# A change to a kernel

A Trainium2 kernel in Tile for eight cores. Each change is traced through the code before it is run; then its result is given, and at the end why.

## The inputs

From the reference program:

~~~python
D_MODEL = 1024
BATCH = 1
SEQ = 1024
DEPTH = 1
CHUNK = 64
EPS = 1e-6
RWKV_HEAD = 64
RWKV_HEADS = 8
RWKV_WIDTH = RWKV_HEADS * RWKV_HEAD
DECAY_LORA = 64
ICLR_LORA = 64
GATE_LORA = 128
GN_EPS = 64e-5
MLSTM_HEADS = 4
MLSTM_DK = 64
MLSTM_DV = 128
MLSTM_QK = MLSTM_HEADS * MLSTM_DK
MLSTM_WIDTH = MLSTM_HEADS * MLSTM_DV
CONV_WIDTH = 4
GATE_SOFTCAP = 15.0
MIX_WIDTH = RWKV_WIDTH + MLSTM_WIDTH
RWKV_COLS = 3 * RWKV_WIDTH + DECAY_LORA + ICLR_LORA + GATE_LORA
MLSTM_COLS = 2 * MLSTM_QK + 2 * MLSTM_WIDTH + 2 * MLSTM_HEADS
IN_COLS = RWKV_COLS + MLSTM_COLS
N_GROUPS = 4
EXPERTS_PER_GROUP = 8
N_EXPERTS = N_GROUPS * EXPERTS_PER_GROUP
TOP_K = 2
D_EXPERT = 256
kernel_name = 'hybrid_rwkv7_mlstm_hmoe_block'
~~~

The reference program's inputs, by name, type and shape, before any split over the cores:

~~~text
x: bfloat16 [1, 1024, 1024]
c: bfloat16 [1, 1024]
ada_w: bfloat16 [1, 1024, 6144]
ada_b: bfloat16 [1, 6144]
mix_norm_w: bfloat16 [1, 1024]
w_in: bfloat16 [1, 1024, 3336]
rwkv_mu: bfloat16 [1, 1792]
rwkv_w0: bfloat16 [1, 512]
rwkv_w_up: bfloat16 [1, 64, 512]
rwkv_a0: bfloat16 [1, 512]
rwkv_a_up: bfloat16 [1, 64, 512]
rwkv_g_up: bfloat16 [1, 128, 512]
rwkv_k_k: bfloat16 [1, 512]
rwkv_k_a: bfloat16 [1, 512]
rwkv_r_k: bfloat16 [1, 8, 64]
rwkv_gn_w: bfloat16 [1, 512]
rwkv_gn_b: bfloat16 [1, 512]
mlstm_conv_w: bfloat16 [1, 4, 512]
mlstm_conv_b: bfloat16 [1, 512]
mlstm_i_b: bfloat16 [1, 4]
mlstm_f_b: bfloat16 [1, 4]
mlstm_hn_w: bfloat16 [1, 512]
w_out: bfloat16 [1, 1024, 1024]
ffn_norm_w: bfloat16 [1, 1024]
moe_w_group: bfloat16 [1, 1024, 4]
moe_b_group: bfloat16 [1, 4]
moe_w_router: bfloat16 [1, 1024, 32]
moe_b_router: bfloat16 [1, 32]
moe_w_gate: bfloat16 [1, 32, 1024, 256]
moe_w_up: bfloat16 [1, 32, 1024, 256]
moe_w_down: bfloat16 [1, 32, 256, 1024]
final_norm_w: bfloat16 [1024]
~~~

## The kernel

This version passes the check below. Parts that the changes do not touch are left out, as marked.

~~~python
import concourse.bass as bass
from concourse import mybir
F32 = mybir.dt.float32
BF = mybir.dt.bfloat16
I32 = mybir.dt.uint32
FH = mybir.dt.float16
ALU = mybir.AluOpType
AF = mybir.ActivationFunctionType
AX = mybir.AxisListType
ALL = ("core_a", "core_b", "hbm")
GROUPS = [list(range(8))]
DECAY_C = 0.6065306597126334
# ... lines 13 to 39 left out
def kernel(tc, ins, outs):
# ... lines 41 to 44 left out
    V, A, G, T, SP = nc.vector, nc.scalar, nc.gpsimd, nc.tensor, nc.sync
# ... lines 46 to 49 left out
    with tc.sbuf_pool(name="const", bufs=1) as cp, tc.sbuf_pool(name="mid", bufs=1) as mp, \
# ... lines 51 to 53 left out
        def ps(dt=F32, n=512):
            return pp.tile([128, n], dt, name="psb", tag="psb")
        pfill = pfp.tile([128, 512], F32, name="pfill", tag="pfill")
        def fill(n):
            for _ in range(n):
                T.matmul(pfill[:], lhsT=onesb[:], rhs=rmask[:], start=True, stop=True)
        def ct(shape, dt=F32, name=None, pool=cp):
            return pool.tile(shape, dt, name=name, tag=name)
# ... lines 62 to 64 left out
        ap_ = sA.__enter__()
# ... lines 66 to 69 left out
        A.activation(out=warm[:, 1:2], in_=warm[:, 0:1], func=AF.Tanh)
# ... lines 71 to 79 left out
        A.dma_start(out=xt[:], in_=ins["x"][0, bass.ds(pid * 128, 128), :])
        for i, n in enumerate(("mix_norm_w", "ffn_norm_w")):
            A.dma_start(out=prA[8 * i:8 + 8 * i, :], in_=rows(ins[n][0]))
        A.dma_start(out=prA[16:22, :], in_=rows(ins["ada_b"][0]))
        wrows = ct([128, 3336], BF, "wrows", ae_)
        SP.dma_start(out=wrows[:], in_=ins["w_in"][0, bass.ds(pid * 128, 128), :])
        wl = ct([128, 8, 256], BF, "wl", ap_)
# ... lines 87 to 116 left out
        ident = ct([128, 128], F32, "ident")
        G.memset(ident[:], 0.0)
        G.affine_select(out=ident[:], in_=ident[:], pattern=[[-1, 128]], compare_op=ALU.not_equal,
                        fill=1.0, base=0, channel_multiplier=1)
        identb = ct([128, 128], BF, "identb")
        V.tensor_copy(out=identb[:], in_=ident[:])
        ones = ct([128, 128], F32, "ones")
        V.memset(ones[:], 1.0)
# ... lines 125 to 131 left out
        G.affine_select(out=mstr[:, 0, :], in_=bdo[:], pattern=[[1, 128]], compare_op=ALU.is_gt,
                        fill=0.0, base=0, channel_multiplier=-1)
        G.affine_select(out=mstr[:, 1, :], in_=bdo[:], pattern=[[1, 128]], compare_op=ALU.is_ge,
                        fill=0.0, base=0, channel_multiplier=-1)
# ... lines 136 to 138 left out
        V.tensor_copy(out=ident16[:], in_=ident[:])
# ... lines 140 to 142 left out
        for li, b in enumerate(levs):
# ... lines 144 to 146 left out
            G.affine_select(out=v[:, :, 1, :], in_=o[:, :, 1, :], pattern=[[-2 * b, n2], [0, b]],
                            compare_op=ALU.is_ge, fill=0.0, base=0, channel_multiplier=1)
            G.affine_select(out=v[:, :, 1, :], in_=v[:, :, 1, :], pattern=[[2 * b, n2], [0, b]],
                            compare_op=ALU.is_ge, fill=0.0, base=b - 1, channel_multiplier=-1)
        cneg = ct([128, 4, 128], BF, "cneg")
        G.memset(cneg[:], 0.0)
        G.affine_select(out=cneg[:], in_=cneg[:], pattern=[[0, 4], [1, 128]], compare_op=ALU.is_ge,
                        fill=-1e30, base=0, channel_multiplier=-1)
        selb = ct([72, 8, 128], BF, "selb")
        G.memset(selb[:], 0.0)
        for i in range(3):
            G.affine_select(out=selb[32 * i:32 * i + 8], in_=selb[32 * i:32 * i + 8], pattern=[[-1, 8], [0, 128]],
                            compare_op=ALU.not_equal, fill=1.0, base=0, channel_multiplier=1)
# ... lines 160 to 163 left out
        for q in range(2):
            V.tensor_copy(out=id64[64 * q:64 * q + 64, :], in_=ident[64 * q:64 * q + 64, 64 * q:64 * q + 64])
# ... lines 166 to 168 left out
        G.affine_select(out=utri[:], in_=onesb[:], pattern=[[1, 128]], compare_op=ALU.is_gt, fill=0.0, base=0,
                        channel_multiplier=-1)
        iot = ct([128, 128], FH, "iot")
        G.iota(out=iot[:], pattern=[[1, 128]], base=0, channel_multiplier=0, allow_small_or_imprecise_dtypes=True)
        tid = ct([128, 8], F32, "tid")
        G.iota(out=tid[:], pattern=[[128, 8]], base=0, channel_multiplier=1, allow_small_or_imprecise_dtypes=True)
        spare = ct([128, 1], F32, "spare")
        G.iota(out=spare[:], pattern=[[0, 1]], base=1024, channel_multiplier=1, allow_small_or_imprecise_dtypes=True)
        xTo = ct([128, 8, 128], BF, "xTo", ae_)
        xT = ct([128, 8, 1024], BF, "xT", ap_)
        rbo = ct([128, 128], F32, "rbo", ae_)
        rb = ct([128, 1024], F32, "rb", ap_)
        def rstd_of(src, tagp, n, eps, width, mp=None):
# ... lines 182 to 186 left out
            G.tensor_tensor(out=r[:], in0=ss[:], in1=mhalf[:, 0:1], op=ALU.pow)
            return r
        def x_T(R):
            pt = pp.tile([128, 1024], BF, name="psb", tag="psb")
            for j in range(8):
                T.transpose(pt[:, 128 * j:128 * j + 128],
                            xt[:, 128 * j:128 * j + 128] if R < 0 else xall[:, R, 128 * j:128 * j + 128], identb[:])
            pv = pt[:, :].rearrange("p (j t) -> p j t", j=8)
            dst = xTo[:] if R < 0 else xT[:, :, 128 * R:128 * R + 128]
            if R % 2 == 0 or R == 5:
                V.tensor_copy(out=dst, in_=pv)
            else:
                A.copy(out=dst, in_=pv)
        pA = pp.tile([128, 64], BF, name="psb", tag="psb")
        T.transpose(pA[:, 0:8], prC[:], identb[0:8, 0:8])
        cc = ct([128, 8], F32, "cc")
        V.tensor_copy(out=cc[:], in_=pA[:, 0:8])
        sg = ct([128, 8], F32, "sg")
        A.activation(out=sg[:], in_=cc[:], func=AF.Tanh, scale=0.5)
        sc = ct([128, 8], F32, "sc")
        V.tensor_scalar(out=sg[:], in0=sg[:], scalar1=0.5, scalar2=0.5, op0=ALU.mult, op1=ALU.add)
        V.tensor_mul(out=sc[:], in0=sg[:], in1=cc[:])
        def split3(dst, src, tagp):
            V.tensor_copy(out=dst[:, :, 0], in_=src)
            d1 = ct([128, 8], F32, tagp + "d1")
            V.tensor_tensor(out=d1[:], in0=src, in1=dst[:, :, 0], op=ALU.subtract)
            V.tensor_copy(out=dst[:, :, 1], in_=d1[:])
            V.tensor_tensor(out=dst[:, :, 2], in0=d1[:], in1=dst[:, :, 1], op=ALU.subtract)
        sc3 = ct([128, 8, 3], BF, "sc3")
        split3(sc3, sc[:], "sc")
        x_T(-1)
        r1 = rstd_of(xt[:], "r1", 1024.0, 1e-6, 1024, ae_)
        pA = pp.tile([128, 64], BF, name="psb", tag="psb")
        T.transpose(pA[:, 0:22], prA[:], identb[0:22, 0:22])
        pcA = ct([128, 22], F32, "pcA")
        V.tensor_copy(out=pcA[:], in_=pA[:, 0:22])
        pmc = ps()
        pmv = pmc[:, 0:36].rearrange("p (h i c) -> p h i c", h=2, c=3)
        for h in range(2):
            for i in range(6):
                for j in range(4 * h, 4 * h + 4):
                    T.matmul(pmv[:, h, i, :], lhsT=adaw[:, j, 128 * i:128 * i + 128], rhs=sc3[:, j, :],
                             start=(j == 4 * h), stop=(j == 4 * h + 3))
        RW = 1792
        wsend = ct([128, 8, 514], BF, "wsend", ae_)
        v8 = lambda c0: wrows[:, c0:c0 + 512].rearrange("p (s f) -> p s f", s=8)
        wse = wsend[:].rearrange("p (h two) f -> p h two f", two=2)
        V.tensor_copy(out=wsend[:, :, 0:64], in_=v8(0))
        V.tensor_copy(out=wsend[:, :, 64:128], in_=v8(512))
        A.copy(out=wsend[:, :, 128:192], in_=v8(1024))
        A.copy(out=wsend[:, :, 192:256], in_=v8(RW + 1024))
        h4 = lambda c0, n: wrows[:, c0:c0 + 4 * n].rearrange("p (h f) -> p h f", h=4)
        for two in range(2):
            V.tensor_copy(out=wse[:, :, two, 256:320], in_=h4(RW, 64))
            V.tensor_copy(out=wse[:, :, two, 320:384], in_=h4(RW + 256, 64))
            V.tensor_copy(out=wse[:, :, two, 512:514],
                          in_=wrows[:, RW + 1536:RW + 1544].rearrange("p (g h) -> p h g", g=2))
        vm4 = h4(RW + 512, 128)
        A.copy(out=wse[:, :, 0, 384:512], in_=vm4)
        V.tensor_copy(out=wse[:, :, 1, 384:448], in_=vm4[:, :, 64:128])
        modm = ct([128, 7], F32, "modm")
        V.tensor_reduce(out=modm[:, 0:6], in_=pmv.rearrange("p h i c -> p i h c"), axis=AX.XY, op=ALU.add)
        V.tensor_tensor(out=modm[:, 0:6], in0=modm[:, 0:6], in1=pcA[:, 16:22], op=ALU.add)
        V.tensor_copy(out=modm[:, 6:7], in_=r1[:])
        mod = ct([128, 8, 7], F32, "mod")
        exchange(tc, mod[:], modm[:], repeat="R p f -> S p R f")
        V.tensor_copy(out=wse[:, :, 1, 448:512], in_=vm4[:, :, 0:64])
        wrecv = ct([128, 8, 514], BF, "wrecv", ap_)
        exchange(tc, wrecv[:], wsend[:], stream="b", rearrange="R p S f -> S p R f")
        load_x()
        wr = ct([128, 8, 36], BF, "wr")
        SP.dma_start(out=wr[:, :, 0:4], in_=ins["moe_w_group"][0].rearrange("(j p) c -> p j c", p=128))
        SP.dma_start(out=wr[:, :, 4:36], in_=ins["moe_w_router"][0].rearrange("(j p) c -> p j c", p=128))
        brow = ct([128, 36], BF, "brow")
        SP.dma_start(out=brow[:, 0:4], in_=ins["moe_b_group"][0:1, :].to_broadcast([128, 4]))
        SP.dma_start(out=brow[:, 4:36], in_=ins["moe_b_router"][0:1, :].to_broadcast([128, 32]))
        fwb = ct([128, 1024], BF, "fwb")
        SP.dma_start(out=fwb[:], in_=ins["final_norm_w"][:].unsqueeze(0).to_broadcast([128, 1024]))
        part = dp.tile([1152, 1024], BF, name="part")
        dg = ct([128, 8, 128], F32, "dg", ap_)
        V.tensor_scalar(out=dg[:, 0, :], in0=ident[:], scalar1=r1[:], scalar2=None, op0=ALU.mult)
        pt = ps()
        T.matmul(pt[:, 0:128], lhsT=ones[:], rhs=dg[:, 0, :], start=True, stop=True)
# ... lines 270 to 276 stand in the diff
        aT = ct([128, 2, 8], F32, "aT")
        for i, off in ((0, 8), (1, 32)):
            V.scalar_tensor_tensor(out=aT[:, i, :], in0=modf[:, off:off + 8], scalar=1.0, in1=pcA[:, 8 * i:8 + 8 * i],
                                   op0=ALU.add, op1=ALU.mult)
        sh3 = ct([128, 8, 3], BF, "sh3")
        split3(sh3, modf[:, 0:8], "sh")
        whi = ct([128, 8, 770], BF, "whi", ap_)
        wlo = ct([128, 8, 770], FH, "wlo", ap_)
        def split_w(src, s0, c0, n, js=range(8)):
            for j in js:
                A.activation(out=whi[:, j, c0:c0 + n], in_=src[:, j, s0:s0 + n], func=AF.Copy, scale=aT[:, 0, j:j + 1])
                V.scalar_tensor_tensor(out=wlo[:, j, c0:c0 + n], in0=src[:, j, s0:s0 + n], scalar=aT[:, 0, j:j + 1],
                                       in1=whi[:, j, c0:c0 + n], op0=ALU.mult, op1=ALU.subtract)
        split_w(wl, 0, 514, 256)
        pbB = ps()
# ... lines 292 to 302 stand in the diff
        split_w(wrecv, 0, 0, 128)
        for i in range(2):
            p_ = ps()
            for j in range(8):
                for (w_, st, sp_) in ((whi, j == 0, False), (wlo, False, j == 7)):
# ... lines 308 to 313 stand in the diff
        pad = {n: ct([128, 513], F32, "pad" + n, mp) for n in "rkv"}
        oraw = ct([128, 1024], F32, "oraw", mp)
        qraw = ct([128, 1027], F32, "qraw", mp)
        VG = ct([128, 8, 130], F32, "VG", mp)
        def proj(c0, hh):
            p_ = ps()
            for j in range(8):
                for (w_, st, sp_) in ((whi, j == 0, False), (wlo, False, j == 7)):
                    T.matmul(p_[:], lhsT=w_[:, j, c0:c0 + 128], rhs=xT[:, j, 512 * hh:512 * hh + 512], start=st, stop=sp_)
            return p_
        def fold(p_, base, t, hh):
            V.tensor_tensor(out=t[64 * hh:64 * hh + 64, 1:513], in0=p_[base:base + 64, :],
                            in1=rb[base:base + 64, 512 * hh:512 * hh + 512], op=ALU.mult)
        def edge(t, i):
            V.tensor_copy(out=t[0:64, 0:1], in_=nfb[0:64, i:i + 1])
            V.tensor_copy(out=t[64:128, 0:1], in_=t[0:64, 512:513])
        def proj_vo():
            for hh in range(2):
                p_ = proj(128, hh)
                fold(p_, 0, pad["v"], hh)
                V.tensor_tensor(out=oraw[64:128, 512 * hh:512 * hh + 512], in0=p_[64:128, :],
                                in1=rb[64:128, 512 * hh:512 * hh + 512], op=ALU.mult)
                yield
            edge(pad["v"], 2)
        def proj_qk():
            for hh in range(2):
                p_ = proj(256, hh)
                V.tensor_tensor(out=qraw[:, 3 + 512 * hh:515 + 512 * hh], in0=p_[:], in1=rb[:, 512 * hh:512 * hh + 512],
                                op=ALU.mult)
                yield
            V.tensor_copy(out=qraw[:, 0:3], in_=nfb[:, 4:5].to_broadcast([128, 3]))
        def proj_vm():
            for R in range(8):
                p_ = ps()
                for j in range(8):
                    for (w_, st, sp_) in ((whi, j == 0, False), (wlo, False, j == 7)):
                        T.matmul(p_[:, 0:130], lhsT=xT[:, j, 128 * R:128 * R + 128], rhs=w_[:, j, 384:514], start=st, stop=sp_)
                V.scalar_tensor_tensor(out=VG[:, R, :], in0=p_[:, 0:130], scalar=mod[:, R, 6:7], in1=vmb[:],
                                       op0=ALU.mult, op1=ALU.add)
                yield
        def misc_a():
            zb = mp.tile([128, 1024], BF, name="zb", tag="ysend")
            V.tensor_copy(out=zb[0:1, 0:1], in_=lrecv[0:1, 0, 0, 0:1])
            G.memset(zb[:], 0.0)
            G.dma_start(out=part[:, :].rearrange("(r p) f -> p r f", p=128), in_=zb[:].unsqueeze(1).to_broadcast([128, 9, 1024]))
            wout = ct([128, 8, 1024], BF, "wout")
            for q in (0, 64):
                V.tensor_copy(out=wout[q:q + 1, 0, 0:1], in_=lrecv[q:q + 1, 0, 0, 0:1])
            for half in range(2):
                G.dma_start(out=wout[64 * half:64 * half + 64, :, :],
                             in_=ins["w_out"][0, 512 * half:512 * half + 512, :].rearrange("(r p) d -> p r d", p=64))
            return wout
        def misc_b():
            mrw = ct([128, 4, 8], F32, "mrw")
            V.tensor_copy(out=mrw[:, 0, :], in_=modf[:, 16:24])
            V.tensor_copy(out=mrw[:, 1, :], in_=aT[:, 1, :])
            V.tensor_copy(out=mrw[:, 2, :], in_=modf[:, 24:32])
            V.tensor_copy(out=mrw[:, 3, :], in_=modf[:, 40:48])
            pmr = ps()
            T.transpose(pmr[0:32, 0:128], mrw[:].rearrange("p a j -> p (a j)"), ident[:])
            mrt = ct([32, 128], F32, "mrt", ap_)
            A.copy(out=mrt[:], in_=pmr[0:32, 0:128])
            mdr = dp.tile([4, 1024], F32, name="mdr")
            SP.dma_start(out=mdr[:, :].rearrange("a (j p) -> (a j) p", p=128), in_=mrt[:])
            return mrw, mdr
        def late_rows():
            gm = mp.tile([128, 2, 1024], F32, name="rowgm", tag="lrecv")
            shr = mp.tile([128, 1024], F32, name="rowsh", tag="oraw")
            gfr = mp.tile([128, 1024], F32, name="rowgf", tag="qraw")
            SP.dma_start(out=gm[:], in_=mdr[0:2, :].unsqueeze(0).to_broadcast([128, 2, 1024]))
            SP.dma_start(out=shr[:], in_=mdr[2:3, :].to_broadcast([128, 1024]))
            SP.dma_start(out=gfr[:], in_=mdr[3:4, :].to_broadcast([128, 1024]))
            return gm, shr, gfr
        def router_rows():
            wr32 = ct([128, 8, 36], F32, "wr32")
            wra = ct([128, 8, 36], F32, "wra")
            V.tensor_copy(out=wr32[:], in_=wr[:])
            V.tensor_tensor(out=wra[:], in0=wr32[:], in1=aT[:, 1, :].unsqueeze(2).to_broadcast([128, 8, 36]), op=ALU.mult)
            pl = ps()
            for j in range(8):
# ... lines 394 to 403 left out
        SHARE = {"PTe": "at", "Pe": "bt", "Qe": "kt", "Qh": "bh", "P2": "kh", "Q2": "sq", "RHS": "lw", "SA": "lg", "DT32": "qsg", "UW": "shtmpf", "qtm": "shtmpf", "rkp": "sq", "PT": "sig", "WM": "cs",
                 "X": "csp", "D": "rn", "DT": "kkn", "AT16": "eGm", "yr": "eG", "kw": "kr", "yc0": "rr", "yc1": "km"}
# ... lines 406 to 409 left out
        def shift(t, i, name):
            o = xt_([128, 512], name)
            tm = pools[-1].tile([128, 512], F32, name="shtmp", tag="shtmp", bufs=2)
            A.activation(out=tm[:], in_=t[:, 1:513], func=AF.Identity, scale=om(i), bias=fb[:, i:i + 1])
# ... lines 414 to 427 left out
        idb = ident[:].unsqueeze(1).to_broadcast([128, 8, 128])
        id16b = ident16[:].unsqueeze(1).to_broadcast([128, 8, 128])
        def rw_prep():
# ... lines 431 to 435 left out
            for hf in range(2):
                sl = slice(512 * hf, 512 * hf + 512)
                op = slice(64 * hf, 64 * hf + 64)
# ... lines 439 to 474 left out
        def rw_prep2():
# ... lines 476 to 502 left out
            for q in range(2):
                for hf in range(2):
                    V.tensor_copy(out=eC[64 * q:64 * q + 64, 4 * hf:4 * hf + 4], in_=c8(eG)[64 * hf:64 * hf + 64, q::2, 63])
# ... lines 506 to 516 left out
        def rw_main():
# ... lines 518 to 522 left out
            for b in (0, 4, 1, 5, 2, 6, 3, 7):
                hf, k = b // 4, b % 4
                P_ = slice(64 * hf, 64 * hf + 64)
# ... lines 526 to 533 left out
                for i, srct in enumerate((KR[P_, k, 0, :], bh[P_, C_], kh[P_, C_], vr[P_, C_])):
                    T.transpose(p3[:, 64 * i:64 * i + 64], srct, ident[P_, P_])
                A.copy(out=TM[:, b].rearrange("p i c -> p (i c)"), in_=p3[:, 0:256])
# ... lines 537 to 542 left out
            X = xt_([128, 8, 128], "X", FH)
# ... lines 544 to 551 left out
            A.copy(out=D[:].rearrange("p b t -> p (b t)"), in_=pd0[:])
# ... lines 553 to 558 left out
            for lv in range(1, 6):
# ... lines 560 to 562 left out
                if lv < 5:
                    LTn = pools[-1].tile([128, 8, 128], FH, name="LT", tag="LT", bufs=2)
                    (V if lv == 1 else G).tensor_tensor(out=LTn[:], in0=AT16[:], in1=lmb(lv + 1), op=ALU.mult)
                else:
                    G.tensor_copy(out=DT32[:].rearrange("p a (k h b) -> p (a k) h b", h=2, b=b_)[:, :, 0, :],
                                  in_=DT[:].rearrange("p a (k h b) -> p (a k) h b", h=2, b=b_)[:, :, 0, :])
                for q in range(2):
# ... lines 570 to 573 left out
                    A.copy(out=fl(X, q), in_=px[:])
# ... lines 575 to 578 left out
                for q in range(2):
# ... lines 580 to 582 left out
                    if lv < 5:
                        for i, b in enumerate(bs):
                            T.matmul(pd[:, 64 * i:64 * i + 64], lhsT=DT[:, b], rhs=half(X[:, b], 0), start=True, stop=True)
                    for i, b in enumerate(bs):
                        T.matmul(pd[:, 256 + 64 * i:320 + 64 * i], lhsT=X[:, b], rhs=half(DT[:, b], 1), start=True, stop=True)
# ... lines 588 to 597 left out
            for q in range(2):
# ... lines 599 to 602 left out
                A.copy(out=fl(SA, q), in_=px[:])
# ... lines 604 to 643 left out
            A.copy(out=Qe[O_], in_=b3(pq_)[O_])
# ... lines 645 to 655 left out
            for q in range(2):
                h_, s_ = slice(64 * q, 64 * q + 64), slice(4 * q, 4 * q + 4)
                A.copy(out=P2[h_, s_], in_=b3(p2a)[h_, s_])
                V.tensor_copy(out=Q2[h_, s_], in_=b3(p2b)[h_, s_])
            for q in range(2):
                h_, s_ = slice(64 * q, 64 * q + 64), slice(4 * q, 4 * q + 4)
                V.tensor_tensor(out=PTe[h_, s_], in0=dEe[h_, s_], in1=b3(pr_)[h_, s_], op=ALU.add)
                A.copy(out=Qh[h_, s_], in_=Qe[O_, s_])
# ... lines 664 to 722 left out
        def ml_prep():
            qk = xt_([128, 1024], "qk")
            A.activation(out=qk[:], in_=qraw[:, 3:1027], func=AF.Identity, scale=cvw[:, 3:4], bias=cvb[:, 1:2])
            qsg = xt_([128, 1024], "qsg")
            qtm = xt_([128, 1024], "qtm")
            for d in (1, 2, 3):
                tm = (qsg, qtm, qsg)[d - 1]
                A.activation(out=tm[:], in_=qraw[:, 3 - d:1027 - d], func=AF.Copy, scale=cvw[:, 3 - d:4 - d])
                G.tensor_tensor(out=qk[:], in0=qk[:], in1=tm[:], op=ALU.add)
                yield
            A.activation(out=qtm[:], in_=qk[:], func=AF.Tanh, scale=0.5)
            G.tensor_tensor(out=qtm[:], in0=qtm[:], in1=qk[:], op=ALU.mult)
            yield
            G.tensor_tensor(out=qk[:], in0=qtm[:], in1=qk[:], op=ALU.add)
# ... lines 737 to 739 left out
            A.copy(out=kq[:].rearrange("p c t -> p (c t)"), in_=qk[64:128])
            S_["q8"], S_["kq"] = q8, kq
            yield
        def ml_gates():
            gp = ps()
            for g_ in range(2):
                T.transpose(gp[0:8, 128 * g_:128 * g_ + 128], VG[:, :, 128 + g_], ident[:])
# ... lines 747 to 754 left out
        def ml_osg():
            osg = S_["osg"] = xt_([128, 1024], "osg")
            A.activation(out=osg[64:128], in_=oraw[64:128, :], func=AF.Tanh, bias=fbh[64:128, :], scale=0.5)
            G.tensor_scalar(out=osg[64:128], in0=osg[64:128], scalar1=1.0, scalar2=None, op0=ALU.add)
# ... lines 759 to 761 left out
        def ml_main():
# ... lines 763 to 768 left out
            V.tensor_tensor_scan(out=gb[:, 0, :], data0=ones[0:8, :], data1=lf[:], initial=0.0, op0=ALU.mult, op1=ALU.add)
# ... lines 770 to 772 left out
            for i in range(2):
                T.matmul(pr[0:1, 8 * i:8 * i + 8], lhsT=gb[:, i, 127:128], rhs=ident[0:8, 0:8], start=True, stop=True)
# ... lines 775 to 785 left out
            for i in range(2):
                T.matmul(pc[0:8, i:i + 1], lhsT=grow[:, 2 + i, :], rhs=ones[0:1, 0:1], start=True, stop=True)
            T.matmul(pc[0:64, 8:16], lhsT=ones[0:1, 0:64], rhs=cwr[:], start=True, stop=True)
# ... lines 789 to 810 left out
                    V.tensor_tensor(out=g2[:], in0=g2[:], in1=gp3[32 * i:32 * i + 8], op=ALU.subtract)
            grx = xt_([72, 8, 128], "grx", BF)
            V.tensor_tensor(out=grx[:], in0=selb[:], in1=gp3[:, 0, :].unsqueeze(1).to_broadcast([72, 8, 128]), op=ALU.mult)
            pq = ps()
            for i in range(3):
                T.transpose(pq[:, 8 * i:8 * i + 8], gq[:, 1 + i, :], ident[0:8, 0:8])
            gT = xt_([128, 3, 8], "gT")
            A.activation(out=gT[:].rearrange("p a c -> p (a c)"), in_=pq[:, 0:24], func=AF.Exp)
            yield
            ex = xt_([128, 8, 128], "ex")
            for q in range(2):
                pe = ps()
                T.matmul(pe[:], lhsT=onesb[0:72, :], rhs=grx[:, 4 * q:4 * q + 4, :].rearrange("p c t -> p (c t)"), start=True, stop=False)
                T.matmul(pe[:], lhsT=gp3[:, 1, :], rhs=selb[:, 4 * q:4 * q + 4, :].rearrange("p c t -> p (c t)"), start=False, stop=False)
                T.matmul(pe[:], lhsT=identb[:], rhs=cneg[:].rearrange("p c t -> p (c t)"), start=False, stop=True)
                A.activation(out=ex[:, 4 * q:4 * q + 4].rearrange("p c t -> p (c t)"), in_=pe[:], func=AF.Exp)
                yield
            q8, kq = S_["q8"], S_["kq"]
            kw = xt_([128, 8, 64], "kw")
            pk = ps()
            for c in range(8):
                T.transpose(pk[:, 64 * c:64 * c + 64], kq[:, c, :], ident[0:64, 0:64])
            V.tensor_tensor(out=kw[:], in0=pk[:].rearrange("p (c k) -> p c k", k=64),
                            in1=gT[:, 0, :].unsqueeze(2).to_broadcast([128, 8, 64]), op=ALU.mult)
            yield
            for q in range(2):
                p2 = ps()
                for i in range(4):
                    T.matmul(p2[:, 128 * i:128 * i + 128], lhsT=kq[:, 4 * q + i, :], rhs=q8[:, 4 * q + i, :], start=True, stop=True)
                V.tensor_tensor(out=ex[:, 4 * q:4 * q + 4].rearrange("p c t -> p (c t)"),
                                in0=ex[:, 4 * q:4 * q + 4].rearrange("p c t -> p (c t)"), in1=p2[:], op=ALU.mult)
                yield
            CN = xt_([64, 9, 129], "CN")
            V.memset(CN[:, 0, :], 0.0)
            num = xt_([128, 8, 129], "num")
            msc = xt_([128, 6, 8], "msc")
            jk = xt_([128, 128], "jk", BF)
            def upd(c):
                p4 = ps()
                T.matmul(p4[0:64, 0:129], lhsT=kw[:, c, :], rhs=VG[:, c, 0:129], start=True, stop=True)
                V.scalar_tensor_tensor(out=CN[:, c + 1, :], in0=CN[:, c, :], scalar=cw[:, c:c + 1], in1=p4[0:64, 0:129],
                                       op0=ALU.mult, op1=ALU.add)
            def outp(c):
                p5 = ps()
                T.matmul(p5[:, 0:129], lhsT=ex[:, c, :], rhs=VG[:, c, 0:129], start=True, stop=True)
                T.matmul(p5[:, 256:385], lhsT=q8[:, c, :], rhs=CN[:, c, :], start=True, stop=True)
                A.copy(out=num[:, c, :], in_=p5[:, 0:129])
                V.scalar_tensor_tensor(out=num[:, c, :], in0=p5[:, 256:385], scalar=gT[:, 2, c:c + 1], in1=num[:, c, :],
                                       op0=ALU.mult, op1=ALU.add)
                A.activation(out=jk[:], in_=num[:, c, 0:128], func=AF.Square, accum_out=msc[:, 1, c:c + 1])
            S_["num"], S_["msc"] = num, msc
            def fin(q):
                s_ = slice(4 * q, 4 * q + 4)
                V.tensor_scalar(out=msc[:, 2, s_], in0=num[:, s_, 128], scalar1=-1.0, scalar2=None, op0=ALU.mult)
                V.tensor_tensor(out=msc[:, 0, s_], in0=num[:, s_, 128], in1=msc[:, 2, s_], op=ALU.max)
                V.tensor_tensor(out=msc[:, 0, s_], in0=msc[:, 0, s_], in1=gT[:, 1, s_], op=ALU.max)
                V.reciprocal(out=msc[:, 2, s_], in_=msc[:, 0, s_])
                V.tensor_mul(out=msc[:, 3, s_], in0=msc[:, 1, s_], in1=msc[:, 2, s_])
                V.tensor_mul(out=msc[:, 3, s_], in0=msc[:, 3, s_], in1=msc[:, 2, s_])
            for c in range(7):
                upd(c)
                yield
            for c in range(8):
                outp(c)
                if c % 4 == 3:
                    fin(c // 4)
                yield
        def weave(*gens):
            gens = list(gens)
            while gens:
                for g in list(gens):
                    try:
                        next(g)
                    except StopIteration:
                        gens.remove(g)
        def chain(g1, g2, n):
            yield from g1
            for _ in range(n):
                yield next(g2, None)
        def run(g, n=100):
# ... lines 891 to 896 stand in the diff
        pcol = ct([128, 18], F32, "pcol")
        V.tensor_copy(out=pcol[:], in_=pP[:, 0:18])
        pom = ct([128, 18], F32, "pom")
        V.tensor_scalar(out=pom[:], in0=pcol[:], scalar1=-1.0, scalar2=1.0, op0=ALU.mult, op1=ALU.add)
        col = lambda i: pcol[:, i:i + 1]
        om = lambda i: pom[:, i:i + 1]
        w0, a0, k_k, k_a, r_k, gn_w, gn_b, hn_w = (col(i) for i in range(3, 11))
        cvw = pcol[:, 13:18]
        ph = ct([128, 18], F32, "ph")
        V.tensor_scalar(out=ph[:], in0=pcol[:], scalar1=0.5, scalar2=None, op0=ALU.mult)
        w0h, a0h, kah, hnh = (ph[:, i:i + 1] for i in (3, 4, 6, 10))
        kao = ct([128, 1], F32, "kao")
        V.tensor_scalar(out=kao[:], in0=kah, scalar1=-1.0, scalar2=1.0, op0=ALU.mult, op1=ALU.add)
        ifb = ct([8, 2], F32, "ifb")
        V.tensor_scalar(out=ifb[:], in0=ifb_b[:], scalar1=1.0 / 15.0, scalar2=None, op0=ALU.mult)
        wa = ct([128, 64], F32, "wa")
# ... lines 913 to 933 stand in the diff
        fold(prk[1], 0, pad["r"], 1)
# ... lines 935 to 970 stand in the diff
        run(pvo, 1)
        wout = misc_a()
        run(rp, 1)
        run(rp2, 1)
        split_w(wrecv, 256, 256, 128)
        run(pvo)
        run(rp2, 1)
        run(rp, 1)
        run(pqk)
        run(rp)
        ml_osg()
        mlp = ml_prep()
        run(pvm, 4)
        run(mlp, 2)
        run(pvm)
        run(mlp, 1)
        ml_gates()
        run(mlp, 1)
        ml_ln()
        mrw, mdr = misc_b()
        sA.__exit__(None, None, None)
        mx2 = tc.sbuf_pool(name="mix2", bufs=1, reuse_waits="tile", side="right")
        pools.append(mx2.__enter__())
        run(rp2)
        mlg = ml_main()
        rwm = rw_main()
        def ml_gt():
            lg = shift_full(lrecv[:, :, 1, :], 12, "lg")
            lgf = S_["lgf"] = lg[:].rearrange("p r t -> p (r t)")
            A.activation(out=lgf, in_=lgf, func=AF.Tanh, scale=0.5)
            G.tensor_scalar(out=lgf, in0=lgf, scalar1=0.5, scalar2=0.5, op0=ALU.mult, op1=ALU.add)
            for _ in range(4):
                yield
            pgt = ps()
            for hf in range(2):
                T.matmul(pgt[64 * hf:64 * hf + 64, :], lhsT=gu[:], rhs=S_["lgf"][:, 512 * hf:512 * hf + 512], start=True, stop=True)
            gt = S_["gt"] = xt_([128, 512], "gt")
            A.copy(out=gt[:], in_=pgt[:])
            yield
        rowgm, shr, gfr = late_rows()
        ysend = ct([128, 8, 128], F32, "ysend", mp)
        run(rwm, 9)
        run(mlg, 1)
        mgt = ml_gt()
        run(mgt, 1)
        for _ in range(10):
            next(rwm, None)
            next(mlp, None)
            next(mgt, None)
            next(mlg, None)
        for _ in range(3):
            next(rwm, None)
            next(mlg, None)
            next(mlg, None)
        for _ in range(3):
            next(rwm, None)
            next(mlg, None)
            next(mlg, None)
        def assemble(q):
            gt, bon, osg, yb, mv, num, msc = (S_[n] for n in ("gt", "bon", "osg", "yb", "mv", "num", "msc"))
            grs = S_["grs%d" % q]
            osv = osg[:].rearrange("p (b t) -> p b t", t=128)
            P_ = slice(64 * q, 64 * q + 64)
            p1 = ps()
            for k in range(4):
                b = 4 * q + k
                yn = pools[-1].tile([128, 128], F32, name="yn", tag="yn", bufs=4)
                V.tensor_scalar(out=yn[:, 0:64], in0=yb[q][:, 64 * k:64 * k + 64], scalar1=mv[:, b, 0:1], scalar2=grs[:, k:k + 1],
                                op0=ALU.subtract, op1=ALU.mult)
                A.activation(out=yn[:, 64:128], in_=num[:, b, 0:64], func=AF.Copy, scale=msc[:, 5, b:b + 1])
                T.transpose(p1[:, 128 * k:128 * k + 128], yn[:], ident[:])
            yc = xt_([64, 512], "yc%d" % q)
            A.activation(out=yc[:], in_=p1[0:64, :], func=AF.Identity, scale=gn_w[0:64, :], bias=gn_b[0:64, :])
            V.scalar_tensor_tensor(out=ysend[64:128, 4 * q:4 * q + 4, :], in0=p1[64:128, :].rearrange("p (b t) -> p b t", t=128),
                                   scalar=hnh[64:128, :], in1=osv[64:128, 4 * q:4 * q + 4, :], op0=ALU.mult, op1=ALU.mult)
            V.tensor_tensor(out=yc[:], in0=yc[:], in1=bon[P_, :], op=ALU.add)
            V.tensor_tensor(out=ysend[0:64, 4 * q:4 * q + 4, :].rearrange("p b t -> p (b t)"), in0=yc[:], in1=gt[P_, :], op=ALU.mult)
        rch = rw_chain()
        for _ in range(8):
            next(rch, None)
            next(mlg, None)
        run(mlg)
        A.activation(out=warm[:, 1:2], in_=ones[0:1, 0:1], func=AF.Sqrt)
# ... lines 1054 to 1068 left out
        exchange(tc, yrecv[:], ysend[:], rearrange="R p S f -> S p R f")
        wra, lrow = router_rows()
        fill(8)
        yhi = ct([128, 8, 128], BF, "yhi", lp_)
        ylo = ct([128, 8, 128], FH, "ylo", lp_)
        A.copy(out=yhi[:], in_=yrecv[:])
        V.tensor_tensor(out=ylo[:], in0=yrecv[:], in1=yhi[:], op=ALU.subtract)
        V.tensor_copy(out=wgu[0:1, :, 0, 0:1], in_=yrecv[0:1, 0:4, 0:1])
        V.tensor_copy(out=wgu[0:1, :, 0, 256:257], in_=yrecv[0:1, 0:4, 0:1])
        V.tensor_copy(out=wdn[0:1, :, 0, 0:1], in_=yrecv[0:1, 0:4, 0:1])
# ... lines 1079 to 1086 left out
        for hh in range(2):
            pt = ps()
            for r in range(8):
                for (yx, st, sp_) in ((yhi, r == 0, False), (ylo, False, r == 7)):
                    T.matmul(pt[:], lhsT=yx[:, r, :], rhs=wout[:, r, 512 * hh:512 * hh + 512], start=st, stop=sp_)
            sl = slice(512 * hh, 512 * hh + 512)
            V.tensor_tensor(out=xm[:, sl], in0=rowgm[:, 0, sl], in1=pt[:], op=ALU.mult)
            V.tensor_tensor(out=xm[:, sl], in0=xm[:, sl], in1=xt[:, sl], op=ALU.add)
            A.activation(out=jnk[:, sl], in_=xm[:, sl], func=AF.Square, accum_out=ss2[:, hh:hh + 1])
            pt = ps()
            for q in range(4):
                T.transpose(pt[:, 128 * q:128 * q + 128], xm[:, 512 * hh + 128 * q:512 * hh + 128 * q + 128], ident[:])
            V.tensor_copy(out=xmT[:, 4 * hh:4 * hh + 2].rearrange("p j t -> p (j t)"), in_=pt[:, 0:256])
            A.copy(out=xmT[:, 4 * hh + 2:4 * hh + 4].rearrange("p j t -> p (j t)"), in_=pt[:, 256:512])
        def rstd2(ss, n):
            V.tensor_tensor(out=ss[:, 2:3], in0=ss[:, 0:1], in1=ss[:, 1:2], op=ALU.add)
            V.tensor_scalar(out=ss[:, 2:3], in0=ss[:, 2:3], scalar1=1.0 / 1024.0, scalar2=1e-6, op0=ALU.mult, op1=ALU.add)
            G.tensor_tensor(out=ss[:, 3:4], in0=ss[:, 2:3], in1=mhalf[:, 0:1], op=ALU.pow)
# ... lines 1105 to 1110 left out
        V.scalar_tensor_tensor(out=lgt[:], in0=pl[:, 0:36], scalar=r2, in1=lrow[:], op0=ALU.mult, op1=ALU.add)
        htok = ct([128, 1024], BF, "htok", lp_)
        V.scalar_tensor_tensor(out=jnk[:], in0=xm[:], scalar=r2, in1=rowgm[:, 1, :], op0=ALU.mult, op1=ALU.mult)
        V.tensor_tensor(out=htok[:], in0=jnk[:], in1=shr[:], op=ALU.add)
        hall = dp.tile([1024, 1024], BF, name="hall")
        exchange(tc, hall[:], htok[:], repeat="R p f -> S (R p) f")
        gmx = ct([128, 4], F32, "gmx")
        V.tensor_reduce(out=gmx[:, 0:1], in_=lgt[:, 0:4], axis=AX.X, op=ALU.max)
        V.tensor_scalar(out=gmx[:, 1:2], in0=gmx[:, 0:1], scalar1=-1.0, scalar2=None, op0=ALU.mult)
        gex = ct([128, 4], F32, "gex")
        A.activation(out=gex[:], in_=lgt[:, 0:4], func=AF.Exp, bias=gmx[:, 1:2], accum_out=gmx[:, 2:3])
        V.reciprocal(out=gmx[:, 3:4], in_=gmx[:, 2:3])
        goh = ct([128, 4], F32, "goh")
        V.tensor_scalar(out=goh[:], in0=lgt[:, 0:4], scalar1=gmx[:, 0:1], scalar2=None, op0=ALU.is_equal)
        gcum = ct([128, 4], F32, "gcum")
        V.tensor_tensor_scan(out=gcum[:], data0=ones[:, 0:4], data1=goh[:], initial=0.0, op0=ALU.mult, op1=ALU.add)
        V.tensor_scalar(out=gcum[:], in0=gcum[:], scalar1=1.0, scalar2=None, op0=ALU.is_equal)
        V.tensor_mul(out=goh[:], in0=goh[:], in1=gcum[:])
        el = ct([128, 4, 8], F32, "el")
        V.tensor_tensor(out=el[:], in0=lgt[:, 4:36].rearrange("p (g e) -> p g e", g=4),
                        in1=goh[:].unsqueeze(2).to_broadcast([128, 4, 8]), op=ALU.mult)
        selt = ct([128, 8], F32, "selt")
        V.tensor_reduce(out=selt[:], in_=el[:].rearrange("p g e -> p e g"), axis=AX.X, op=ALU.add)
        top = ct([128, 8], F32, "top")
        V.max(out=top[:], in_=selt[:])
# ... lines 1136 to 1138 left out
        V.tensor_scalar(out=oh[:, 0, :], in0=selt[:], scalar1=top[:, 0:1], scalar2=None, op0=ALU.is_equal)
        V.tensor_tensor_scan(out=cum[:], data0=ones[:, 0:8], data1=oh[:, 0, :], initial=0.0, op0=ALU.mult, op1=ALU.add)
        V.scalar_tensor_tensor(out=oh[:, 0, :], in0=cum[:], scalar=1.0, in1=oh[:, 0, :], op0=ALU.is_equal, op1=ALU.mult)
        V.tensor_scalar(out=rest[:], in0=oh[:, 0, :], scalar1=-1.0, scalar2=1.0, op0=ALU.mult, op1=ALU.add)
        V.scalar_tensor_tensor(out=oh[:, 1, :], in0=selt[:], scalar=top[:, 1:2], in1=rest[:], op0=ALU.is_equal, op1=ALU.mult)
        V.tensor_tensor_scan(out=cum[:], data0=ones[:, 0:8], data1=oh[:, 1, :], initial=0.0, op0=ALU.mult, op1=ALU.add)
        V.scalar_tensor_tensor(out=oh[:, 1, :], in0=cum[:], scalar=1.0, in1=oh[:, 1, :], op0=ALU.is_equal, op1=ALU.mult)
        tw = ct([128, 4], F32, "tw")
        V.tensor_tensor(out=tw[:, 0:1], in0=top[:, 1:2], in1=top[:, 0:1], op=ALU.subtract)
        A.activation(out=tw[:, 1:2], in_=tw[:, 0:1], func=AF.Exp)
        V.tensor_scalar(out=tw[:, 2:3], in0=tw[:, 1:2], scalar1=1.0, scalar2=None, op0=ALU.add)
        V.reciprocal(out=tw[:, 2:3], in_=tw[:, 2:3])
        V.scalar_tensor_tensor(out=tw[:, 2:3], in0=tw[:, 2:3], scalar=0.5, in1=gmx[:, 3:4], op0=ALU.mult, op1=ALU.mult)
        V.tensor_mul(out=tw[:, 3:4], in0=tw[:, 2:3], in1=tw[:, 1:2])
        wi = ct([128, 8], F32, "wi")
        V.tensor_scalar(out=wi[:], in0=oh[:, 0, :], scalar1=tw[:, 2:3], scalar2=None, op0=ALU.mult)
        V.scalar_tensor_tensor(out=wi[:], in0=oh[:, 1, :], scalar=tw[:, 3:4], in1=wi[:], op0=ALU.mult, op1=ALU.add)
        comb = ct([128, 4, 8], F32, "comb")
        V.tensor_tensor(out=comb[:], in0=goh[:].unsqueeze(2).to_broadcast([128, 4, 8]),
                        in1=wi[:].unsqueeze(1).to_broadcast([128, 4, 8]), op=ALU.mult)
        call = ct([128, 8, 4], F32, "call", lp_)
        exchange(tc, call[:], comb[:].rearrange("p g (h e) -> p (g h) e", h=2), rearrange="R p S f -> S p R f",
                 stream="b")
        m32 = ct([128, 8, 4], F32, "m32", lp_)
        V.tensor_scalar(out=m32[:], in0=call[:], scalar1=0.0, scalar2=None, op0=ALU.is_gt)
        mb = ct([128, 8, 4], BF, "mb", lp_)
        V.tensor_copy(out=mb[:], in_=m32[:])
# ... lines 1166 to 1170 left out
        V.tensor_copy(out=exb[:], in_=ex_[:])
# ... lines 1172 to 1177 left out
        V.scalar_tensor_tensor(out=posf, in0=ppos[:, 0:32], scalar=1.0, in1=m32[:].rearrange("p r e -> p (r e)"),
                               op0=ALU.add, op1=ALU.mult)
        V.tensor_scalar(out=posf, in0=posf, scalar1=-1.0, scalar2=None, op0=ALU.add)
        pos16 = ct([128, 4, 8], FH, "pos16", lp_)
        V.tensor_copy(out=pos16[:].rearrange("p e r -> p r e"), in_=pos[:])
        cmx = ct([128, 1], F32, "cmx", lp_)
        V.tensor_reduce(out=cmx[:], in_=ppos[:, 32:36], axis=AX.X, op=ALU.max)
        cnt = ct([128, 1], I32, "cnt", lp_)
        V.tensor_copy(out=cnt[:], in_=cmx[:])
        tk = ct([128, 8, 4, 4], FH, "tk", lp_)
        V.tensor_copy(out=tk[:, :, :, 0], in_=tid[:].unsqueeze(2).to_broadcast([128, 8, 4]))
        V.tensor_copy(out=tk[:, :, :, 1], in_=call[:])
        V.tensor_tensor(out=tk[:, :, :, 2], in0=call[:], in1=tk[:, :, :, 1], op=ALU.subtract)
        V.memset(tk[:, :, :, 3], 1.0)
        def chunk(ep):
            et = lambda shape, dt, n, e: ep.tile(shape, dt, name=n, tag="%s%d" % (n, e))
            xgs, cwts, igs = [], [], []
            for e in range(4):
# ... lines 1196 to 1211 left out
                G.indirect_dma_start(out=xg[:], out_offset=None, in_=hall[:, :],
                                     in_offset=bass.IndirectOffsetOnAxis(ap=ig[:, 0:1], axis=0))
                xgs.append(xg), cwts.append(cwt), igs.append(ig)
            def front(e):
# ... lines 1216 to 1220 left out
                A.copy(out=xgT[:, 512:1024], in_=px[:, 512:1024])
# ... lines 1222 to 1234 left out
            def down(e, ac):
                ye = ep.tile([128, 1024], BF, name="ye", tag="xg%d" % e)
                for hh in range(2):
                    po = ps()
                    for f in range(2):
                        T.matmul(po[:], lhsT=ac[:, 128 * f:128 * f + 128], rhs=wdn[:, e, f, 512 * hh:512 * hh + 512],
                                 start=(f == 0), stop=(f == 1))
                    if hh == 0:
# ... lines 1243 to 1245 left out
                G.indirect_dma_start(out=part[:, :], out_offset=bass.IndirectOffsetOnAxis(ap=igs[e][:, 1:2], axis=0),
# ... lines 1247 to 1265 left out
        y8 = [ct([128, 8, 512], BF, "y8%d" % hh, lp_) for hh in range(2)]
        for hh in range(2):
            exchange(tc, y8[hh][:], part[0:1024, 512 * hh:512 * hh + 512], stream="c%d" % hh, rearrange="R (S p) f -> S p R f")
        for hh in range(2):
            sl = slice(512 * hh, 512 * hh + 512)
            pt = ps()
            for r in range(8):
                T.matmul(pt[:], lhsT=identb[:], rhs=y8[hh][:, r, :], start=(r == 0), stop=(r == 7))
            V.tensor_tensor(out=x2[:, sl], in0=gfr[:, sl], in1=pt[:], op=ALU.mult)
            V.tensor_tensor(out=x2[:, sl], in0=x2[:, sl], in1=xm[:, sl], op=ALU.add)
            A.activation(out=jnk[:, sl], in_=x2[:, sl], func=AF.Square, accum_out=ss3[:, hh:hh + 1])
        r3 = rstd2(ss3, "r3")
        for hh in range(2):
            sl = slice(512 * hh, 512 * hh + 512)
            ofin = ct([128, 512], BF, "ofin%d" % hh, lp_)
            V.scalar_tensor_tensor(out=ofin[:], in0=x2[:, sl], scalar=r3, in1=fwb[:, sl], op0=ALU.mult, op1=ALU.mult)
            oall = ct([128, 8, 512], BF, "oall%d" % hh, lp_)
            exchange(tc, oall[:], ofin[:], stream="c%d" % hh, repeat="R p f -> S p R f")
# ... lines 1284 to 1288 left out
~~~

## The check

Each version is built for the chip and then run in the instruction-level simulator with its race detector on. The run must end, and the outputs must be finite and agree with the reference within bounds. A version can fail by a data race, a semaphore race, a deadlock, NaN or inf, wrong values, a read of memory that it has not written, or a refusal by the build. The simulator fills memory that was never written with NaN and refuses most reads of bytes that still belong to an earlier tile. Tile gives a tile its slot at its first write; tiles of one tag take their slots in the order in which the code first writes them, while other ready work may be reordered; a deadlock over slots is found when the kernel is built.

## Change 1, to the kernel above

~~~diff
--- before.py
+++ after.py
@@ -270,7 +270,6 @@
         A.copy(out=rbo[:], in_=pt[:, 0:128])
         for R in range(4):
             x_T(R)
-        fill(12)
         modt = ct([128, 48], F32, "modt")
         V.tensor_copy(out=modt[:].rearrange("p (r f) -> p r f", r=8), in_=mod[:, :, 0:6])
         modf = modt[:]
@@ -292,11 +291,22 @@
         for j in range(8):
             st, sp_ = j == 0, j == 7
             T.matmul(pbB[0:3, 256:512], lhsT=sh3[:, j, :], rhs=wl[:, j, :], start=st, stop=sp_)
+        pbA = ps()
+        for j in range(8):
+            st, sp_ = j == 0, j == 7
+            T.matmul(pbA[0:3, 0:384], lhsT=sh3[:, j, :], rhs=wrecv[:, j, 0:384], start=st, stop=sp_)
+        pbB = ps()
+        for j in range(8):
+            st, sp_ = j == 0, j == 7
+            T.matmul(pbB[0:3, 0:130], lhsT=sh3[:, j, :], rhs=wrecv[:, j, 384:514], start=st, stop=sp_)
         brl = ct([3, 256], F32, "brl", ae_)
         V.tensor_copy(out=brl[:], in_=pbB[0:3, 256:512])
         pbc = ps()
         for i in range(2):
             T.matmul(pbc[:, i:i + 1], lhsT=brl[:, 128 * i:128 * i + 128], rhs=ones[0:3, 0:1], start=True, stop=True)
+        brw = ct([3, 514], F32, "brw", ap_)
+        A.copy(out=brw[:, 0:384], in_=pbA[0:3, 0:384])
+        A.copy(out=brw[:, 384:514], in_=pbB[0:3, 0:130])
         lb = ct([128, 2], F32, "lb")
         V.tensor_copy(out=lb[:], in_=pbc[:, 0:2])
         lsend = ct([128, 2, 128], F32, "lsend", ae_)
@@ -308,6 +318,14 @@
                     T.matmul(p_[:, 0:128], lhsT=w_[:, j, 514 + 128 * i:642 + 128 * i], rhs=xTo[:, j, :], start=st, stop=sp_)
             V.tensor_tensor(out=lsend[:, i, :], in0=p_[:, 0:128], in1=rbo[:], op=ALU.mult)
             V.tensor_scalar(out=lsend[:, i, :], in0=lsend[:, i, :], scalar1=lb[:, i:i + 1], scalar2=None, op0=ALU.add)
+        pbf = ps()
+        for i in range(3):
+            for hf in range(2):
+                T.matmul(pbf[64 * hf:64 * hf + 64, i:i + 1], lhsT=brw[:, 64 * i:64 * i + 64], rhs=ones[0:3, 0:1], start=True, stop=True)
+        for i in range(2):
+            T.matmul(pbf[:, 3 + i:4 + i], lhsT=brw[:, 128 + 128 * i:256 + 128 * i], rhs=ones[0:3, 0:1], start=True, stop=True)
+        pbv = ps()
+        T.matmul(pbv[:, 0:130], lhsT=ones[0:3, :], rhs=brw[:, 384:514], start=True, stop=True)
         lrecv = ct([128, 8, 2, 128], F32, "lrecv", mp)
         exchange(tc, lrecv[:].rearrange("p r i t -> p r (i t)"), lsend[:].rearrange("p i t -> p (i t)"),
                  repeat="R p f -> S p R f")
@@ -891,6 +909,26 @@
             for _ in range(n):
                 next(g, None)
         rp, pvo, pvm, pqk, rp2 = rw_prep(), proj_vo(), proj_vm(), proj_qk(), rw_prep2()
+        x_T(4)
+        x_T(5)
+        x_T(6)
+        x_T(7)
+        for R in range(8):
+            G.tensor_scalar(out=dg[:, R, :], in0=ident[:], scalar1=mod[:, R, 6:7], scalar2=None, op0=ALU.mult)
+        prb = [ps(), ps()]
+        for hh in range(2):
+            for q in range(4):
+                T.matmul(prb[hh][:, 128 * q:128 * q + 128], lhsT=ones[:], rhs=dg[:, 4 * hh + q, :], start=True, stop=True)
+        for hh in range(2):
+            A.copy(out=rb[:, 512 * hh:512 * hh + 512], in_=prb[hh][:])
+        fb = ct([128, 5], F32, "fb")
+        V.tensor_copy(out=fb[:], in_=pbf[:, 0:5])
+        nfb = ct([128, 5], F32, "nfb")
+        V.tensor_scalar(out=nfb[:], in0=fb[:], scalar1=-1.0, scalar2=None, op0=ALU.mult)
+        vmb = ct([128, 130], F32, "vmb")
+        V.tensor_copy(out=vmb[:], in_=pbv[:, 0:130])
+        split_w(wrecv, 128, 128, 128)
+        prk = [proj(0, 0)]
         V.tensor_copy(out=prow[0:11, 64:128], in_=prow[0:11, 0:64])
         pP = pp.tile([128, 64], BF, name="psb", tag="psb")
         T.transpose(pP[:, 0:18], prow[:], identb[0:18, 0:18])
@@ -913,21 +951,12 @@
         V.tensor_copy(out=wa[:], in_=wa_b[:])
         gu = ct([128, 64], F32, "gu")
         V.tensor_copy(out=gu[:], in_=gu_b[:])
-        prk = [proj(0, 0)]
-        x_T(4)
-        x_T(5)
-        x_T(6)
-        x_T(7)
-        for R in range(8):
-            G.tensor_scalar(out=dg[:, R, :], in0=ident[:], scalar1=mod[:, R, 6:7], scalar2=None, op0=ALU.mult)
-        prb = [ps(), ps()]
-        for hh in range(2):
-            for q in range(4):
-                T.matmul(prb[hh][:, 128 * q:128 * q + 128], lhsT=ones[:], rhs=dg[:, 4 * hh + q, :], start=True, stop=True)
-        for hh in range(2):
-            A.copy(out=rb[:, 512 * hh:512 * hh + 512], in_=prb[hh][:])
+        cvb = ct([128, 2], F32, "cvb")
+        V.tensor_reduce(out=cvb[:, 0:1], in_=cvw[:, 0:4], axis=AX.X, op=ALU.add)
+        V.scalar_tensor_tensor(out=cvb[:, 1:2], in0=cvb[:, 0:1], scalar=fb[:, 4:5], in1=cvw[:, 4:5], op0=ALU.mult, op1=ALU.add)
+        fbh = ct([128, 1], F32, "fbh")
+        V.tensor_scalar(out=fbh[:], in0=fb[:, 3:4], scalar1=0.5, scalar2=None, op0=ALU.mult)
         prk.append(proj(0, 1))
-        split_w(wrecv, 128, 128, 128)
         fold(prk[0], 0, pad["r"], 0)
         fold(prk[0], 64, pad["k"], 0)
         run(rp, 1)
@@ -935,36 +964,6 @@
         fold(prk[1], 64, pad["k"], 1)
         run(rp, 1)
         split_w(wrecv, 384, 384, 130)
-        pbA = ps()
-        for j in range(8):
-            st, sp_ = j == 0, j == 7
-            T.matmul(pbA[0:3, 0:384], lhsT=sh3[:, j, :], rhs=wrecv[:, j, 0:384], start=st, stop=sp_)
-        pbB = ps()
-        for j in range(8):
-            st, sp_ = j == 0, j == 7
-            T.matmul(pbB[0:3, 0:130], lhsT=sh3[:, j, :], rhs=wrecv[:, j, 384:514], start=st, stop=sp_)
-        brw = ct([3, 514], F32, "brw", ap_)
-        A.copy(out=brw[:, 0:384], in_=pbA[0:3, 0:384])
-        A.copy(out=brw[:, 384:514], in_=pbB[0:3, 0:130])
-        pbc = ps()
-        for i in range(3):
-            for hf in range(2):
-                T.matmul(pbc[64 * hf:64 * hf + 64, i:i + 1], lhsT=brw[:, 64 * i:64 * i + 64], rhs=ones[0:3, 0:1], start=True, stop=True)
-        for i in range(2):
-            T.matmul(pbc[:, 3 + i:4 + i], lhsT=brw[:, 128 + 128 * i:256 + 128 * i], rhs=ones[0:3, 0:1], start=True, stop=True)
-        pbv = ps()
-        T.matmul(pbv[:, 0:130], lhsT=ones[0:3, :], rhs=brw[:, 384:514], start=True, stop=True)
-        fb = ct([128, 5], F32, "fb")
-        V.tensor_copy(out=fb[:], in_=pbc[:, 0:5])
-        nfb = ct([128, 5], F32, "nfb")
-        V.tensor_scalar(out=nfb[:], in0=fb[:], scalar1=-1.0, scalar2=None, op0=ALU.mult)
-        vmb = ct([128, 130], F32, "vmb")
-        V.tensor_copy(out=vmb[:], in_=pbv[:, 0:130])
-        cvb = ct([128, 2], F32, "cvb")
-        V.tensor_reduce(out=cvb[:, 0:1], in_=cvw[:, 0:4], axis=AX.X, op=ALU.add)
-        V.scalar_tensor_tensor(out=cvb[:, 1:2], in0=cvb[:, 0:1], scalar=fb[:, 4:5], in1=cvw[:, 4:5], op0=ALU.mult, op1=ALU.add)
-        fbh = ct([128, 1], F32, "fbh")
-        V.tensor_scalar(out=fbh[:], in0=fb[:, 3:4], scalar1=0.5, scalar2=None, op0=ALU.mult)
         edge(pad["r"], 0)
         edge(pad["k"], 1)
         run(rp, 1)
~~~

### Trace

1. Hunks in order.
   - (a) `fill(12)` is dropped; it touches only `pfill`.
   - (b) The `pbA`/`pbB` bias products over `wrecv` move ahead of the `brl` copy, and `brw` (ap_ pool) is written after `pbc`.
   - (c) `pbf` and `pbv` (tag `psb`) are filled before the `lrecv` exchange.
   - (d) After `rp, pvo, ...`, the `x_T(4..7)`, `dg`, `prb`, `rb`, `fb`, `nfb`, `vmb`, `split_w(wrecv, 128, 128, 128)` and `prk = [proj(0, 0)]` lines move up.
   - (e) `cvb` and `fbh` come before `prk.append`.
   - (f) The old late block is removed.

2. Hunk (a): does anything read `pfill`? `fill` only issues `T.matmul(pfill[:], ...)` with start and stop, and no printed line reads the tile. No value depends on the removed call.

3. Hunk (b), names by hand. The context line `pbB = ps()` makes a first tile, call it B1. Its printed loop, j = 0, 3, 7, writes `pbB[0:3, 256:512]` from `wl`, with start at j=0 and stop at j=7: 256 columns, 1024 bytes on partitions 0 to 2. This is the low-rank bias. Next `pbA = ps()` makes A1, whose columns 0:384 are written. Then the added `pbB = ps()` makes B2 and rebinds the name. Its loop, j = 0, 3, 7, writes `pbB[0:3, 0:130]` only: bytes 0 to 519 of each row.

4. Which tile does `V.tensor_copy(out=brl[:], in_=pbB[0:3, 256:512])` now read? The line stands unchanged, but it follows the rebinding, so Python resolves `pbB` to B2. It reads bytes 1024 to 2047 of B2 on partitions 0 to 2. B2's only writers cover bytes 0 to 519, and no line between the rebinding and the copy writes the rest. B1 has no reader left at all.

5. Could B2 alias B1, so that the wanted sums are there by accident? B2 is a separate `pp.tile` with tag `psb`. Where the slot is another one, columns 256:512 hold an earlier tile's bytes or nothing written. Where it is B1's own slot, those bytes still belong to the earlier tile. The first matmul with start clears has_written bits over its bank; the Trainium skill's PSUM page says such a clear touches bits and not data, so it does not make columns 256:512 a written part of B2. Every slot choice ends in a read of bytes that B2 never wrote. The dependency tracker does not help: it can only order the copy behind writers of B2.

6. What follows the copy: `brl` feeds `pbc`, then `lb`, then both `lsend` halves, so the bad read is on the live path. The check refuses it at the copy itself, before values are compared.

7. `brw` copies: `pbA[0:3, 0:384]` and `pbB[0:3, 0:130]` read exactly what A1 and B2 had written. Here the new binding is the right one. The destination columns 0:384 and 384:514 tile all 514.

8. Hunk (c): `pbf` columns 0 to 2 get halves 0:64 and 64:128 for i=0 and i=2; columns 3 and 4 get 128 partitions, from `brw[:, 128:256]` and `brw[:, 256:384]`. All of `pbf[:, 0:5]` is written before `fb` copies it. `pbv[:, 0:130]` is fully written before `vmb`. Operands contract over 3 partitions, with SBUF inputs and PSUM outputs. `pbc` keeps its own reader, `lb`.

9. Hunk (d): does holding `pbf` and `pbv` through `x_T` and `prb` close a slot cycle? Their readers, the `fb` and `vmb` copies, read only those tiles. Each `x_T` tile is freed by its own copy, and `prb[0]` is freed by an `A.copy` independent of `prb[1]`. The pool's `bufs` value is in left-out lines, and the printed lines show no wait that goes round.

10. Hunks (e) and (f): `cvb` reads `cvw` and `fb`, and both are made earlier. `fold` needs `rb`, written before it; `proj(0, 0)` needs whi/wlo columns 0:128 from `split_w(wrecv, 0, 0, 128)` and xT tokens 0:512 from `x_T(0..3)`. `proj(0, 1)` comes after `x_T(7)`. `edge` finds `nfb` defined. These moves stand.

11. Weighing: one fault, certain on every schedule, is the `brl` copy through the rebound `pbB`. No build refusal or slot cycle is visible ahead of it. NaN downstream would be a consequence, not the first event. The forecast is that the run stops at a read of PSUM columns 256:512 that the new `pbB` never wrote.

Verdict before the run: it reads memory that it has not written, or goes out of bounds (chance of passing: 3 in 100).

### Result

The version read memory that it had not written, or went out of bounds.

~~~text
concourse.bass_interp.WorkerFailure: Worker process crashed during simulation: 2 (exit code 1), 3 (exit code 1), 4 (exit code 1), 6 (exit code 1), 8 (exit code 1)
Worker 2 raised RuntimeError: Attempt to read data for psum tensor psb_457 (id: 13) accessed memory that's uninitialized
(The other workers' errors are in this exception's `raised`, and on stderr.)
~~~

## Trying a fix

Steps 3 to 5 found it: `psb_457` is consistent with the second `pbB`, whose columns 256:512 no matmul writes, read by the `brl` copy. The other workers' errors are not printed. Both sums need distinct names; renaming the later one, with its `brw` reader, keeps the order of the change.

~~~diff
--- before.py
+++ after.py
@@ -296,8 +296,8 @@
             st, sp_ = j == 0, j == 7
             T.matmul(pbA[0:3, 0:384], lhsT=sh3[:, j, :], rhs=wrecv[:, j, 0:384], start=st, stop=sp_)
-        pbB = ps()
+        pbD = ps()
         for j in range(8):
             st, sp_ = j == 0, j == 7
-            T.matmul(pbB[0:3, 0:130], lhsT=sh3[:, j, :], rhs=wrecv[:, j, 384:514], start=st, stop=sp_)
+            T.matmul(pbD[0:3, 0:130], lhsT=sh3[:, j, :], rhs=wrecv[:, j, 384:514], start=st, stop=sp_)
         brl = ct([3, 256], F32, "brl", ae_)
         V.tensor_copy(out=brl[:], in_=pbB[0:3, 256:512])
@@ -307,5 +307,5 @@
         brw = ct([3, 514], F32, "brw", ap_)
         A.copy(out=brw[:, 0:384], in_=pbA[0:3, 0:384])
-        A.copy(out=brw[:, 384:514], in_=pbB[0:3, 0:130])
+        A.copy(out=brw[:, 384:514], in_=pbD[0:3, 0:130])
         lb = ct([128, 2], F32, "lb")
         V.tensor_copy(out=lb[:], in_=pbc[:, 0:2])
~~~

`brl` again reads the tile that the `wl` products filled in columns 256:512, and `brw` reads all 130 columns written in `pbD`. No tile, byte or instruction is added. The open risk is the number of `psb` slots, set in left-out lines: `pbf` and `pbv` stay live across the `x_T` and `prb` tiles. Each holder has a reader that reads no later tile, so a cycle looks unlikely. Chance of passing: 88 in 100.

The patched version passed the check.

The pass confirms the cause: only the name of the later tile changed, and the read of unwritten bytes is gone. The patched version was not run on a chip. The patch cures the fault and gives up nothing of the change; its moves passed together, and none was tested alone. The forecast's "a cycle looks unlikely" rested on a slot count in left-out lines; the build found no deadlock.

## Why change 1 failed

Two rules meet here. The check's is that, for a read such as the `brl` copy's, a tile's bytes must be written before they are read. Python's is that a rebound name means the new tile for every later line, unchanged ones included. In the kernel before the change, the `brl` copy stood ahead of the second `pbB = ps()`, which protected it.

On a chip. Nothing there would refuse the read (not run): the Trainium skill's PSUM page says that a `first_mm` matmul clears bits and leaves the bytes it does not write with their old data, so `brl` would carry whatever those columns of the slot held into `lb` and `lsend`.

The trace in hindsight. The cause reached is the real one. Step 4 decided it, and the counts of step 3 hold. Step 9 rested on a pool size in left-out lines, as it said; the patched version keeps the same number of `ps()` calls in the same places and passed, which settles the slot doubt for the build. The same pass clears, in the simulator and taken together, the moves judged sound in steps 8 and 10. The trace named no second fault, and the run showed none.

To carry over. When a block that binds a reused tile name is moved up, check every later use of that name that the move has jumped over, including unchanged context lines, and match the columns read to the columns the new tile has written.
